# A change to a kernel

A Trainium2 kernel in Tile. Each change is traced through the code before it is run; then its result is given, and at the end why.

## The inputs

From the reference program:

~~~python
D_MODEL = 1024
BATCH = 1
SEQ = 512
DEPTH = 1
N_META = 16
HGRN_DK = 128
HGRN_HEADS = D_MODEL // HGRN_DK
HGRN_DV = D_MODEL // HGRN_HEADS
HGRN_WIDTH = HGRN_HEADS * HGRN_DK
CHUNK = 64
POOL_WINDOWS = (2, 4, 8, 16)
POOL_GROUPS = len(POOL_WINDOWS)
POOL_GROUP_DIM = 128
POOL_WIDTH = POOL_GROUPS * POOL_GROUP_DIM
D_FF = -(-8 * D_MODEL // (3 * 256)) * 256
EPS = 1e-6
SPLIT_SIZES = (HGRN_WIDTH, HGRN_WIDTH, HGRN_HEADS * HGRN_DV, HGRN_HEADS * HGRN_DV,
               POOL_WIDTH, D_MODEL, D_MODEL)
SPLIT_POINTS = tuple(int(v) for v in np.cumsum(SPLIT_SIZES)[:-1])
IN_WIDTH = int(sum(SPLIT_SIZES))
kernel_name = "hgrn2_pool_gated_hybrid"
_drawn_inputs = setup_inputs
def setup_inputs(seed: int = 0) -> dict:
    key = jax.random.key(seed)
    ks = jax.random.split(key, 17)
    f32 = jnp.float32
    def w(k, shape, fan_in):
        return jax.random.normal(k, shape, f32) * (fan_in ** -0.5)
    def gain(k, shape):
        return 1.0 + 0.02 * jax.random.normal(k, shape, f32)
    return {
        "x": jax.random.normal(ks[0], (BATCH, SEQ, D_MODEL), f32),
        "meta_tokens": jax.random.normal(ks[1], (N_META, D_MODEL), f32),
        "norm_mix_g": gain(ks[2], (DEPTH, D_MODEL)),
        "w_in": w(ks[3], (DEPTH, D_MODEL, IN_WIDTH), D_MODEL),
        "lb_raw": 0.5 * jax.random.normal(ks[4], (DEPTH + 1, HGRN_WIDTH), f32),
        "hgrn_norm_g": gain(ks[5], (DEPTH, HGRN_DV)),
        "pool_w": w(ks[6], (DEPTH, POOL_GROUPS, POOL_GROUP_DIM, POOL_GROUP_DIM), POOL_GROUP_DIM),
        "pool_scale": gain(ks[7], (DEPTH, POOL_WIDTH)),
        "w_branch_a": w(ks[8], (DEPTH, HGRN_HEADS * HGRN_DV, D_MODEL), HGRN_HEADS * HGRN_DV),
        "w_branch_b": w(ks[9], (DEPTH, POOL_WIDTH, D_MODEL), POOL_WIDTH),
        "w_out": w(ks[10], (DEPTH, D_MODEL, D_MODEL), D_MODEL),
        "norm_ffn_g": gain(ks[11], (DEPTH, D_MODEL)),
        "w_ffn_gate": w(ks[12], (DEPTH, D_MODEL, D_FF), D_MODEL),
        "w_ffn_up": w(ks[13], (DEPTH, D_MODEL, D_FF), D_MODEL),
        "w_ffn_down": w(ks[14], (DEPTH, D_FF, D_MODEL), D_FF),
        "norm_final_g": gain(ks[15], (D_MODEL,)),
    }
def setup_inputs(seed=0):
    import zlib
    import numpy as np
    out = dict(_drawn_inputs(seed))
    spreads = {}
    factors = {'meta_tokens': 2.872,
     'norm_mix_g': 4.128,
     'lb_raw': 3.059,
     'hgrn_norm_g': 23.577,
     'pool_scale': 22.086,
     'norm_ffn_g': 15.952,
     'norm_final_g': 8.171}
    for name, (base, spread) in spreads.items():
        noise = np.random.default_rng([zlib.crc32(name.encode()), seed]).standard_normal(out[name].shape)
        drawn = base * np.exp(spread * noise) if base else spread * noise
        out[name] = __import__('jax').numpy.asarray(drawn.astype(out[name].dtype))
    for name, factor in factors.items():
        out[name] = (out[name] * factor).astype(out[name].dtype)
    return out
~~~

## The kernel

This version passes the check below.

~~~python
from contextlib import ExitStack
import concourse.bass as bass
import concourse.tile as tile
from concourse import mybir
from concourse.masks import make_identity
from concourse._compat import with_exitstack
F32 = mybir.dt.float32
F32R = mybir.dt.float32r
I32 = mybir.dt.int32
AF = mybir.ActivationFunctionType
ALU = mybir.AluOpType
AX = mybir.AxisListType
P = 128
D = 1024
T = 512
NM = 16
TT = T + NM
TR = 576
KT = D // P
NH = 8
NG = 4
NC = T // P
POOL = 512
DFF = 2816
NF = DFF // P
EPS = 1e-6
O_Q, O_F, O_I, O_OG, O_P, O_GA, O_GB = 0, 1024, 2048, 3072, 4096, 4608, 5632
def f32(ap):
    return ap.bitcast(F32)
@with_exitstack
def hybrid_layer(ctx: ExitStack, tc: tile.TileContext, x, meta_tokens, norm_mix_g, w_in, lb_raw,
                 hgrn_norm_g, pool_w, pool_scale, w_branch_a, w_branch_b, w_out, norm_ffn_g,
                 w_ffn_gate, w_ffn_up, w_ffn_down, norm_final_g, out):
    nc = tc.nc
    cst = ctx.enter_context(tc.tile_pool(name="cst", bufs=1))
    wp = ctx.enter_context(tc.tile_pool(name="wp", bufs=3))
    big = ctx.enter_context(tc.tile_pool(name="big", bufs=1))
    g4 = ctx.enter_context(tc.tile_pool(name="g4", bufs=22))
    sm = ctx.enter_context(tc.tile_pool(name="sm", bufs=2))
    psm = ctx.enter_context(tc.tile_pool(name="psm", bufs=5, space=bass.MemoryType.PSUM))
    psh = ctx.enter_context(tc.tile_pool(name="psh", bufs=3, space=bass.MemoryType.PSUM))
    w_in = w_in[0]
    w_branch_a, w_branch_b, w_out = w_branch_a[0], w_branch_b[0], w_out[0]
    w_ffn_gate, w_ffn_up, w_ffn_down = w_ffn_gate[0], w_ffn_up[0], w_ffn_down[0]
    def g4t(name, dt=F32, shape=(P, 1024)):
        return g4.tile(list(shape), dt, tag="g4", name=name)
    def t5(name, cols=T):
        return sm.tile([P, TT], F32, tag="t5", name=name, bufs=8)[:, 0:cols]
    def bank(pool, name):
        return pool.tile([P, 512], F32, tag=pool.name, name=name)
    xt = []
    for c in range(NC):
        t = g4t(f"x{c}")
        xt.append(t)
    xm = g4t("xm")
    gmb = g4t("gmb")
    prow = cst.tile([32, P], F32, name="prow")
    pw = cst.tile([P, 4, P], F32, name="pw")
    def load_x(c):
        nc.sync.dma_start(xt[c], x[0, c * P:(c + 1) * P, :])
    ident = cst.tile([P, P], F32, name="ident")
    make_identity(nc, ident)
    mhalf = cst.tile([P, 4], F32, name="mhalf")
    nc.gpsimd.memset(mhalf, -0.5)
    mask = cst.tile([P, 5, 16], F32, name="mask")
    ones = cst.tile([P, 32], F32, name="ones")
    nc.vector.memset(ones, 1.0)
    maski = mask.bitcast(I32)
    def make_masks():
        for m, (h, step, hi) in enumerate(((1, 2, 0), (1, 2, 1), (2, 4, 1), (4, 8, 3), (8, 16, 7))):
            wide = sm.tile([P, 4, 16], F32, tag="mw", name=f"mw{m}", bufs=1)
            nc.gpsimd.memset(wide, 1.0)
            v = wide.rearrange("p c (b h) -> p c b h", h=h)
            for op_lo in (True, False):
                nc.gpsimd.affine_select(out=v, in_=v, compare_op=ALU.is_ge, fill=0.0, base=0 if op_lo else hi,
                                        pattern=[[-32, 4], [-step, 16 // h], [0, h]] if op_lo else
                                        [[32, 4], [step, 16 // h], [0, h]],
                                        channel_multiplier=1 if op_lo else -1)
            nc.vector.reduce_sum(mask[:, m, :], wide.rearrange("p c b -> p b c"), axis=AX.X)
    class Weights:
        def __init__(self):
            self.src, self.raw, self.parts, self.used = [], [], [], 0
        def add(self, src, kt, cols):
            self.src.append((src, kt, cols))
        def load(self, n):
            while len(self.raw) < min(n, len(self.src)):
                i = len(self.raw)
                src, kt, cols = self.src[i]
                raw = wp.tile([P, kt, cols], F32, tag="wr", name=f"wr{i}")
                nc.sync.dma_start(raw, src.rearrange("(k p) c -> p k c", p=P))
                self.raw.append(raw)
        def split(self, n):
            n = min(n, len(self.src))
            self.load(n)
            while len(self.parts) < n:
                self.high()
                self.low()
        def high(self):
            i = len(self.parts)
            _, kt, cols = self.src[i]
            h = wp.tile([P, kt, cols], F32R, tag="wh", name=f"wh{i}")
            nc.scalar.copy(out=h, in_=self.raw[i])
            self.parts.append([h])
        def low(self, eng=nc.vector):
            i = len(self.parts) - 1
            _, kt, cols = self.src[i]
            l = wp.tile([P, kt, cols], F32R, tag="wl", name=f"wl{i}")
            eng.tensor_sub(l, self.raw[i], f32(self.parts[i][0]))
            self.parts[i].append(l)
        def get(self, ahead=1):
            i = self.used
            self.used += 1
            self.split(i + 1 + ahead)
            self.load(i + 3 + ahead)
            return self.parts[i]
    W = Weights()
    def add_rows(w, rows, c0, cols, kn):
        for r in range(0, rows, kn * P):
            W.add(w[r:r + kn * P, c0:c0 + cols], kn, cols)
    def mm3(ps, sh, sl, mh, ml, first=True, last=True):
        nc.tensor.matmul(ps, sh, mh, start=first, stop=False)
        nc.tensor.matmul(ps, sh, ml, start=False, stop=False)
        nc.tensor.matmul(ps, sl, mh, start=False, stop=last)
    def rstd_of(ss, n, dim, name, rows=P):
        r = sm.tile([P, 4], F32, tag="rstd", name=name, bufs=6)
        nc.gpsimd.tensor_scalar(out=r[:rows, :n], in0=ss[:rows], scalar1=1.0 / dim, scalar2=EPS,
                                op0=ALU.mult, op1=ALU.add)
        nc.gpsimd.tensor_tensor(out=r[:rows, :n], in0=r[:rows, :n], in1=mhalf[:rows, :n], op=ALU.pow)
        return r
    def add_branch_b(j):
        add_rows(w_in, D, O_GB + j * 256, 256, 4)
        add_rows(w_branch_b, POOL, j * 256, 256, 4)
    def add_group(g):
        for o in (O_F, O_I, O_Q):
            add_rows(w_in, D, o + g * 256, 256, 4)
    add_group(0)
    for j in range(2):
        add_rows(w_in, D, O_P + j * 256, 256, 4)
    add_group(1)
    add_branch_b(0)
    add_branch_b(1)
    add_group(2)
    add_branch_b(2)
    add_group(3)
    add_branch_b(3)
    for j in range(4):
        add_rows(w_in, D, O_OG + j * 256, 256, 4)
    for j in range(4):
        add_rows(w_in, D, O_GA + j * 256, 256, 4)
        add_rows(w_branch_a, D, j * 256, 256, 4)
    for half in range(2):
        add_rows(w_out, D, half * 512, 512, 2)
    for j in range(NF // 2):
        add_rows(w_ffn_gate, D, j * 256, 256, 4)
        add_rows(w_ffn_up, D, j * 256, 256, 4)
    for half in range(2):
        add_rows(w_ffn_down, DFF, half * 512, 512, 2)
    nTh = big.tile([P, KT, TR], F32R, tag="bigA", name="nTh")
    nTl = big.tile([P, KT, TR], F32R, tag="bigB", name="nTl")
    def squares(src, rows, name):
        sq = g4t(f"sq_{name}")
        ss = sm.tile([P, 1], F32, tag="ss", name=f"ss_{name}", bufs=4)
        nc.scalar.activation(sq[:rows], src[:rows], AF.Square, accum_out=ss[:rows])
        return rstd_of(ss, 1, D, f"r_{name}", rows)
    def scale_rows(src, r, rows, gb, name):
        n = g4t(f"n_{name}")
        for q in range(2):
            qs = slice(q * 512, (q + 1) * 512)
            nc.vector.scalar_tensor_tensor(out=n[:rows, qs], in0=src[:rows, qs], scalar=r[:rows, 0:1],
                                           in1=gb[:rows, qs], op0=ALU.mult, op1=ALU.mult)
        return n
    def norm_rows(src, rows, gb, name):
        return scale_rows(src, squares(src, rows, name), rows, gb, name)
    def transposes(n, rows, name, q, pool=psh):
        ps = bank(pool, f"tp_{name}{q}")
        for j in range(4):
            k = 4 * q + j
            nc.tensor.transpose(ps[:, j * P:j * P + rows], n[:rows, k * P:(k + 1) * P],
                                ident[:rows, :rows])
        return ps.rearrange("p (k t) -> p k t", t=P)[:, :, :rows]
    def high_part(v, rows, th, col, q):
        nc.scalar.copy(out=th[:, 4 * q:4 * q + 4, col:col + rows], in_=v)
    def low_part(v, rows, th, tl, col, q):
        nc.vector.tensor_sub(tl[:, 4 * q:4 * q + 4, col:col + rows], v,
                             f32(th[:, 4 * q:4 * q + 4, col:col + rows]))
    def to_feature_major(n, rows, th, tl, col, name):
        for q in range(2):
            v = transposes(n, rows, name, q)
            high_part(v, rows, th, col, q)
            low_part(v, rows, th, tl, col, q)
    load_x(0)
    nc.sync.dma_start(gmb, norm_mix_g[0].partition_broadcast(P))
    load_x(1)
    W.load(1)
    nc.sync.dma_start(prow[0:16], lb_raw.rearrange("l (h p) -> (l h) p", p=P))
    nc.sync.dma_start(prow[16:20], pool_scale.rearrange("l (h p) -> (l h) p", p=P))
    nc.sync.dma_start(prow[20:21], hgrn_norm_g)
    nc.sync.dma_start(prow[21:29], norm_mix_g.rearrange("l (h p) -> (l h) p", p=P))
    load_x(2)
    W.load(2)
    nc.sync.dma_start(xm[:NM], meta_tokens)
    load_x(3)
    W.load(3)
    nc.sync.dma_start(pw, pool_w[0].rearrange("g c d -> c g d"))
    par = cst.tile([P, 93], F32, name="par")
    lmx = cst.tile([P, 8], F32, name="lmx")
    le = cst.tile([P, 16], F32, name="le")
    lb = cst.tile([P, 8], F32, name="lb")
    oml = cst.tile([P, 8], F32, name="oml")
    pscale = par[:, 16:20]
    hgain = par[:, 20:21]
    def load_parameters():
        pps = bank(psm, "pps")
        nc.tensor.transpose(pps[:, 0:29], prow[0:29, :], ident[0:29, 0:29])
        nc.vector.tensor_copy(par[:, 0:29], pps[:, 0:29])
    def parameters():
        nc.vector.tensor_tensor(lmx, par[:, 0:8], par[:, 8:16], ALU.max)
        nc.vector.tensor_sub(le[:, 0:8], par[:, 0:8], lmx)
        nc.vector.tensor_sub(le[:, 8:16], par[:, 8:16], lmx)
        nc.scalar.activation(le, le, AF.Exp)
        nc.vector.tensor_add(oml, le[:, 0:8], le[:, 8:16])
        nc.vector.reciprocal(oml, oml)
        nc.vector.tensor_mul(lb, le[:, 0:8], oml)
        nc.vector.tensor_scalar(out=oml, in0=lb, scalar1=-1.0, scalar2=1.0, op0=ALU.mult, op1=ALU.add)
    NT = lambda k: (nTh[:, k, 0:TT], nTl[:, k, 0:TT])
    def pair(hs, ls):
        def f(k):
            ts = slice((k % 2) * T, (k % 2 + 1) * T)
            return hs[k // 2][:, ts], ls[k // 2][:, ts]
        return f
    def product(name, mov, nk, done, cuts=((0, T),)):
        pss = [[bank(psm, f"pj_{name}{j}{i}")[:, 0:b - a] for i, (a, b) in enumerate(cuts)] for j in range(2)]
        for k0 in range(0, nk, 4):
            wh, wl = W.get()
            for j in range(2):
                js = slice(j * P, (j + 1) * P)
                for k in range(4):
                    mh, ml = mov(k0 + k)
                    for ps, (a, b) in zip(pss[j], cuts):
                        mm3(ps, wh[:, k, js], wl[:, k, js], mh[:, a:b], ml[:, a:b],
                            k0 + k == 0, k0 + k == nk - 1)
                    yield
                if k0 + 4 == nk:
                    done(j, pss[j])
    CUT = 256
    METAS = ((0, CUT), (CUT, TT))
    oT = [None] * NG
    grp = [None] * NG
    def load_group(g, first=False):
        F, kk, qq = g4t(f"F{g}"), g4t(f"k{g}"), g4t(f"q{g}")
        Fm = sm.tile([P, 2, NM], F32, tag="Fm", name=f"Fm{g}")
        km = sm.tile([P, 2, NM], F32, tag="km", name=f"km{g}")
        vt = big.tile([P, D], F32, tag=f"tok{g}", name=f"v{g}")
        vm = sm.tile([NM, 2 * P], F32, tag="vm", name=f"vm{g}")
        grp[g] = F, kk, qq, Fm, km, vt, vm
        def f_done(hh, ps):
            hd = 2 * g + hh
            p0, p1 = ps
            fv = F[:, hh * T:(hh + 1) * T]
            nc.scalar.activation(fv[:, 0:CUT], p0, AF.Sigmoid)
            nc.scalar.activation(fv[:, CUT:T], p1[:, 0:T - CUT], AF.Sigmoid)
            nc.scalar.activation(Fm[:, hh, :], p1[:, T - CUT:TT - CUT], AF.Sigmoid)
            for t, o in ((fv, kk[:, hh * T:(hh + 1) * T]), (Fm[:, hh, :], km[:, hh, :])):
                nc.vector.tensor_scalar(out=t, in0=t, scalar1=oml[:, hd:hd + 1],
                                        scalar2=lb[:, hd:hd + 1], op0=ALU.mult, op1=ALU.add)
                nc.vector.tensor_scalar(out=o, in0=t, scalar1=-1.0, scalar2=1.0,
                                        op0=ALU.mult, op1=ALU.add)
        if first:
            yield from first_product(f_done)
        else:
            yield from product(f"f{g}", NT, KT, f_done, METAS)
        vT = []
        def v_done(hh, ps):
            t = t5(f"vT{g}{hh}", TT)
            nc.scalar.copy(out=t[:, 0:CUT], in_=ps[0])
            nc.scalar.copy(out=t[:, CUT:TT], in_=ps[1])
            vT.append(t)
        yield from product(f"v{g}", NT, KT, v_done, METAS)
        def q_done(hh, ps):
            sg = t5(f"sgq{g}{hh}")
            nc.scalar.activation(sg, ps[0], AF.Sigmoid)
            nc.vector.tensor_mul(qq[:, hh * T:(hh + 1) * T], ps[0], sg)
        for i, _ in enumerate(product(f"q{g}", NT, KT, q_done)):
            yield
            if i in (4, 5):
                pt = bank(psh, f"pvt{g}{i}")
                for c2 in range(2):
                    for hh in range(2):
                        c = 2 * (i - 4) + c2
                        nc.tensor.transpose(pt[:, c2 * 256 + hh * P:c2 * 256 + (hh + 1) * P],
                                            vT[hh][:, c * P:(c + 1) * P], ident)
                nc.scalar.copy(out=vt[:, (i - 4) * 512:(i - 3) * 512], in_=pt)
            elif i == 6:
                pt = bank(psh, f"pvm{g}")
                for hh in range(2):
                    nc.tensor.transpose(pt[:NM, hh * P:(hh + 1) * P], vT[hh][:, T:TT], ident)
                nc.vector.tensor_copy(vm, pt[:NM, 0:2 * P])
    def first_product(done):
        pss = [[bank(psm, f"pj_f0{j}{i}")[:, 0:b - a] for i, (a, b) in enumerate(METAS)] for j in range(2)]
        order = {mybir.EngineType.PE, mybir.EngineType.Activation, mybir.EngineType.DVE, mybir.EngineType.Pool}
        mk = tc.manual_schedule(engines=order)
        mk.__enter__()
        warm = bank(psh, "warm")
        for i in range(30):
            nc.tensor.transpose(warm[:, 0:P], ident, ident)
        def hl(v, rows, col, q):
            high_part(v, rows, nTh, col, q)
            low_part(v, rows, nTh, nTl, col, q)
        def part(i, b, passes=range(3)):
            a, e = METAS[i]
            h, l = W.parts[b]
            for p in passes:
                for j in range(2):
                    js = slice(j * P, (j + 1) * P)
                    for k in range(4):
                        mh, ml = NT(4 * b + k)
                        nc.tensor.matmul(pss[j][i], (h, l, h)[p][:, k, js], (mh, mh, ml)[p][:, a:e],
                                         start=b == 0 and p == 0 and k == 0, stop=b == 1 and p == 2 and k == 3)
        r0 = squares(xt[0], P, "x0")
        r1 = squares(xt[1], P, "x1")
        n0 = scale_rows(xt[0], r0, P, gmb, "x0")
        v00 = transposes(n0, P, "x0", 0)
        v01 = transposes(n0, P, "x0", 1)
        high_part(v00, P, nTh, 0, 0)
        high_part(v01, P, nTh, 0, 1)
        n1 = scale_rows(xt[1], r1, P, gmb, "x1")
        low_part(v00, P, nTh, nTl, 0, 0)
        low_part(v01, P, nTh, nTl, 0, 1)
        W.high()
        W.low(nc.gpsimd)
        hl(transposes(n1, P, "x1", 0), P, P, 0)
        hl(transposes(n1, P, "x1", 1), P, P, 1)
        r2 = squares(xt[2], P, "x2")
        load_parameters()
        part(0, 0)
        W.high()
        W.low()
        n2_ = scale_rows(xt[2], r2, P, gmb, "x2")
        r3 = squares(xt[3], P, "x3")
        rm = squares(xm, NM, "m")
        part(0, 1, (0, 1))
        n3 = scale_rows(xt[3], r3, P, gmb, "x3")
        nm_ = g4t("n_m")
        nc.vector.tensor_scalar(out=nm_[:NM], in0=xm[:NM], scalar1=rm[:NM, 0:1], scalar2=None, op0=ALU.mult)
        v20 = transposes(n2_, P, "x2", 0)
        v21 = transposes(n2_, P, "x2", 1)
        high_part(v20, P, nTh, 2 * P, 0)
        high_part(v21, P, nTh, 2 * P, 1)
        part(0, 1, (2,))
        mt = g4t("mt")[:, 0:KT * NM].rearrange("p (k t) -> p k t", t=NM)
        tm = bank(psh, "tp_m").rearrange("p (k t) -> p k t", t=NM)[:, 0:KT, :]
        for k in range(KT):
            nc.tensor.transpose(tm[:, k, :], nm_[:NM, k * P:(k + 1) * P], ident[:NM, :NM])
        nc.vector.tensor_tensor(mt, tm, par[:, 21:29].unsqueeze(2).to_broadcast([P, KT, NM]), ALU.mult)
        nc.scalar.copy(out=nTh[:, :, T:TT], in_=mt)
        low_part(v20, P, nTh, nTl, 2 * P, 0)
        low_part(v21, P, nTh, nTl, 2 * P, 1)
        hl(transposes(n3, P, "x3", 0), P, 3 * P, 0)
        hl(transposes(n3, P, "x3", 1), P, 3 * P, 1)
        nc.vector.tensor_sub(nTl[:, :, T:TT], mt, f32(nTh[:, :, T:TT]))
        parameters()
        W.high()
        W.low()
        part(1, 0)
        part(1, 1)
        W.used = 2
        W.load(5)
        for j in range(2):
            done(j, pss[j])
        make_masks()
        mk.__exit__(None, None, None)
        yield
    def halves(ap, h):
        v = ap.rearrange("p (b two h) -> p b two h", two=2, h=h)
        return v[:, :, 0, :], v[:, :, 1, :]
    def totals(t, h, n, out):
        a, b = halves(t, 1)
        nc.vector.tensor_mul(out, a[:, :, 0], b[:, :, 0])
    def widen(t, h, k, q=None):
        a, b = halves(t, 1)
        if q is not None:
            q1 = halves(q, h)[1]
            nc.vector.tensor_tensor(q1, q1, a.to_broadcast(list(q1.shape)), ALU.mult)
        k0 = halves(k, h)[0]
        nc.vector.tensor_tensor(k0, k0, b.to_broadcast(list(k0.shape)), ALU.mult)
    def hgrn(g):
        F, kk, qq, Fm, km, vt, vm = grp[g]
        scT, Q, tt = g4t(f"scT{g}"), g4t(f"Q{g}"), g4t(f"tt{g}")
        tot = {1: F}
        off = 0
        for h in (2, 4, 8, 16, 32, 64, 128):
            tot[h] = tt[:, off:off + 1024 // h]
            off += 1024 // h
        nc.vector.tensor_mul(Q, qq, F)
        M2 = g4t(f"M2{g}").rearrange("p (w c) -> p w c", c=32)
        dS = t5(f"dS{g}", 256).rearrange("p (i c) -> p i c", c=32)
        E = t5(f"E{g}")
        qe, qo = halves(qq, 1)
        ke = halves(kk, 1)[0]
        nc.vector.tensor_mul(E, qe[:, :, 0], ke[:, :, 0])
        nc.scalar.copy(out=M2[:, :, 0:16], in_=qo[:, :, 0].rearrange("p (w b) -> p w b", b=16))
        totals(F, 1, 1024, tot[2])
        kmf = km.rearrange("p a m -> p (a m)")
        tm = Fm.rearrange("p a m -> p (a m)")
        for h in (1, 2, 4, 8):
            widen(tm, h, kmf)
            if h < 8:
                t2 = sm.tile([P, 16 // h], F32, tag="tm", name=f"tm{g}_{h}")
                totals(tm, h, 32 // h, t2)
                tm = t2
        yield
        sc4 = scT.rearrange("p (i c) -> p i c", c=P)
        nc.gpsimd.memset(scT, 0.0)
        wins = [(i, c) for i in range(8) for c in range(4)]
        def masked(m, h):
            return maski[:, m, :].rearrange("p (b h) -> p b h", h=h).unsqueeze(1).to_broadcast([P, 8, 16 // h, h])
        for h in (1, 2, 4, 8, 16, 32, 64):
            ps = bank(psh, f"psc{g}_{h}")
            if h == 1:
                for c in range(4):
                    nc.tensor.matmul(ps[32 * c:32 * c + 32, 0:P], ones, E.rearrange(
                        "p (i w b) -> p i w b", i=8, w=4)[:, :, c, :], start=True, stop=True)
            elif h <= 8:
                n = 32 if h == 2 else 16
                for i, c in wins:
                    o = (4 * i + c) * 32
                    mv = M2[:, 4 * i + c, :] if h == 2 else halves(Q[:, o:o + 32], h)[1]
                    nc.tensor.matmul(ps[32 * c:32 * c + 32, i * n:(i + 1) * n], kk[:, o:o + 32], mv,
                                     start=True, stop=True)
            else:
                m = min(h, 32)
                for i in range(8):
                    for b in range(0, P, 2 * h):
                        o = i * P + b
                        for a in range(0, h, m):
                            nc.tensor.matmul(ps[b + a:b + a + m, i * h:(i + 1) * h], kk[:, o + a:o + a + m],
                                             Q[:, o + h:o + 2 * h], start=True, stop=True)
            if h == 4:
                pk = bank(psh, f"pkm{g}")
                for hh in range(2):
                    nc.tensor.transpose(pk[:NM, hh * P:(hh + 1) * P], km[:, hh, :], ident)
                kmT = sm.tile([NM, 2 * P], F32, tag="kmT", name=f"kmT{g}", bufs=1)
                nc.vector.tensor_copy(kmT, pk[:NM, 0:2 * P])
            if h == 16:
                pS = bank(psh, f"pS{g}")
                for hh in range(2):
                    hs = slice(hh * P, (hh + 1) * P)
                    nc.tensor.matmul(pS[:, hs], kmT[:, hs], vm[:, hs], start=True, stop=True)
                S = sm.tile([P, 2 * P], F32, tag="S", name=f"S{g}_0", bufs=5)
                nc.vector.tensor_copy(S, pS[:, 0:2 * P])
                Ss = [S]
            widen(tot[h], h, kk, Q)
            if h > 1:
                totals(tot[h], h, 1024 // h, tot[2 * h])
            if h == 1:
                nc.scalar.copy(out=M2[:, :, 16:32].rearrange("p w (b h) -> p w b h", h=2),
                               in_=halves(Q, 2)[1].rearrange("p (w b) h -> p w b h", b=8))
                nc.vector.tensor_tensor(dS[:, :, 0:32:2], ps[:, 0:P].rearrange("p (i b) -> p i b", i=8),
                                        mask[:, 0, :].unsqueeze(1).to_broadcast([P, 8, 16]), ALU.mult)
            elif h <= 8:
                v = ps[:, 0:256 if h == 2 else P].rearrange("p (i c) -> p i c", i=8)
                if h == 2:
                    nc.vector.tensor_tensor(dS[:, :, 1:32:2], v[:, :, 0:16],
                                            mask[:, 1, :].unsqueeze(1).to_broadcast([P, 8, 16]), ALU.mult)
                    v = v[:, :, 16:32]
                nc.vector.copy_predicated(
                    dS.rearrange("p i (b two h) -> p i b two h", two=2, h=h)[:, :, :, 1, :],
                    masked({2: 2, 4: 3, 8: 4}[h], h), v.rearrange("p i (b h) -> p i b h", h=h))
                if h == 8:
                    for c in range(4):
                        nc.scalar.copy(out=sc4[32 * c:32 * c + 32, :, 32 * c:32 * c + 32],
                                       in_=dS[32 * c:32 * c + 32])
            else:
                for b in range(0, P, 2 * h):
                    nc.scalar.copy(out=sc4[b:b + h, :, b + h:b + 2 * h],
                                   in_=ps[b:b + h, 0:8 * h].rearrange("p (i c) -> p i c", i=8))
            yield
        khT = g4t(f"khT{g}")
        pt = [bank(psh, f"pkt{g}_{i}") for i in range(2)]
        for c in range(3):
            for hh in range(2):
                nc.tensor.transpose(pt[c // 2][:, (c % 2) * 256 + hh * P:(c % 2) * 256 + (hh + 1) * P],
                                    kk[:, hh * T + c * P:hh * T + (c + 1) * P], ident)
        nc.scalar.copy(out=khT[:, 0:512], in_=pt[0])
        nc.scalar.copy(out=khT[:, 512:768], in_=pt[1][:, 0:256])
        yield
        pU = [bank(psh, f"pU{g}_{i}") for i in range(2)]
        for c in range(3):
            for hh in range(2):
                nc.tensor.matmul(pU[c // 2][:, (c % 2) * 256 + hh * P:(c % 2) * 256 + (hh + 1) * P],
                                 khT[:, c * 256 + hh * P:c * 256 + (hh + 1) * P],
                                 vt[:, c * 256 + hh * P:c * 256 + (hh + 1) * P], start=True, stop=True)
        for c in range(3):
            S2 = sm.tile([P, 2 * P], F32, tag="S", name=f"S{g}_{c + 1}", bufs=5)
            for hh in range(2):
                hs = slice(hh * P, (hh + 1) * P)
                e = hh * 4 + c
                nc.vector.scalar_tensor_tensor(
                    out=S2[:, hs], in0=Ss[c][:, hs], scalar=tot[128][:, e:e + 1],
                    in1=pU[c // 2][:, (c % 2) * 256 + hh * P:(c % 2) * 256 + (hh + 1) * P],
                    op0=ALU.mult, op1=ALU.add)
            Ss.append(S2)
        yield
        on = g4t(f"on{g}")
        for cp in range(2):
            po = bank(psh, f"po{g}_{cp}")
            for c2 in range(2):
                c = 2 * cp + c2
                for hh in range(2):
                    dst = po[:, c2 * 256 + hh * P:c2 * 256 + (hh + 1) * P]
                    ts = slice(hh * T + c * P, hh * T + (c + 1) * P)
                    nc.tensor.matmul(dst, Q[:, ts], Ss[c][:, hh * P:(hh + 1) * P], start=True, stop=False)
                    nc.tensor.matmul(dst, scT[:, ts], vt[:, c * 256 + hh * P:c * 256 + (hh + 1) * P],
                                     start=False, stop=True)
            sq = t5(f"osq{g}_{cp}")
            nc.scalar.activation(sq, po, AF.Square)
            ss = sm.tile([P, 4], F32, tag="oss", name=f"oss{g}_{cp}")
            nc.vector.reduce_sum(ss, sq.rearrange("p (i e) -> p i e", e=P), axis=AX.X)
            r = rstd_of(ss, 4, P, f"or{g}_{cp}")
            nc.vector.tensor_tensor(on[:, cp * 512:(cp + 1) * 512].rearrange("p (i e) -> p i e", e=P),
                                    po.rearrange("p (i e) -> p i e", e=P),
                                    r[:, 0:4].unsqueeze(2).to_broadcast([P, 4, P]), ALU.mult)
        yield
        og = g4t(f"oT{g}")
        for hh in range(2):
            pt = bank(psh, f"pot{g}_{hh}")
            for c in range(4):
                nc.tensor.transpose(pt[:, c * P:(c + 1) * P], on[:, c * 256 + hh * P:c * 256 + (hh + 1) * P], ident)
            nc.scalar.activation(og[:, hh * T:(hh + 1) * T], pt, AF.Copy, scale=hgain)
        oT[g] = og
    ybh, ybl, mB = [None] * 2, [None] * 2, [None] * 4
    pls = [None] * 4
    def pool_sums(i):
        def p_done(j, ps):
            g = 2 * i + j
            win = 2 << g
            p0, p1 = ps
            u = t5(f"u{g}", TT)
            nc.scalar.copy(out=u[:, NM:NM + CUT], in_=p0)
            nc.scalar.copy(out=u[:, NM + CUT:TT], in_=p1[:, 0:T - CUT])
            nc.scalar.copy(out=u[:, 0:NM], in_=p1[:, T - CUT:TT - CUT])
            s, lo = u, 0
            for e in range(g + 1):
                st = 1 << e
                lo2 = lo + st if e < g else NM
                s2 = t5(f"us{g}_{e}", TT)
                nc.vector.tensor_add(s2[:, lo2:TT], s[:, lo2:TT], s[:, lo2 - st:TT - st])
                s, lo = s2, lo2
            pl = t5(f"pl{g}")
            nc.vector.scalar_tensor_tensor(out=pl, in0=s[:, NM:TT], scalar=1.0 / win, in1=u[:, NM:TT],
                                           op0=ALU.mult, op1=ALU.subtract)
            pls[g] = pl
        yield from product(f"p{i}", NT, KT, p_done, METAS)
    def pool_mix(i):
        ybh[i], ybl[i] = g4t(f"ybh{i}", F32R), g4t(f"ybl{i}", F32R)
        for j in range(2):
            g = 2 * i + j
            py = bank(psm, f"py{g}")
            nc.tensor.matmul(py, pw[:, g, :], pls[g], start=True, stop=True)
            yh = ybh[i][:, j * T:(j + 1) * T]
            nc.scalar.activation(yh, py, AF.Copy, scale=pscale[:, g:g + 1])
            nc.vector.scalar_tensor_tensor(out=ybl[i][:, j * T:(j + 1) * T], in0=py,
                                           scalar=pscale[:, g:g + 1], in1=f32(yh),
                                           op0=ALU.mult, op1=ALU.subtract)
            yield
    def gates(name):
        sgs = []
        def done(i, ps):
            sg = t5(f"sg{name}{i}")
            nc.scalar.activation(sg, ps[0], AF.Sigmoid)
            sgs.append(sg)
        return sgs, done
    def branch_b(j):
        sgs, done = gates(f"b{j}")
        yield from product(f"gb{j}", NT, KT, done)
        mB[j] = g4t(f"mB{j}")
        yield from product(f"b{j}", pair(ybh, ybl), 4, lambda i, ps: nc.vector.tensor_mul(
            mB[j][:, i * T:(i + 1) * T], ps[0], sgs[i]))
    yah, yal = [None] * 4, [None] * 4
    def gate_a(j):
        yah[j], yal[j] = g4t(f"yah{j}", F32R), g4t(f"yal{j}", F32R)
        def done(i, ps):
            sg, ya = t5(f"sgo{j}{i}"), t5(f"ya{j}{i}")
            ts = slice(i * T, (i + 1) * T)
            nc.scalar.activation(sg, ps[0], AF.Sigmoid)
            nc.vector.tensor_mul(ya, ps[0], sg)
            nc.vector.tensor_mul(ya, ya, oT[j][:, ts])
            nc.scalar.copy(out=yah[j][:, ts], in_=ya)
            nc.vector.tensor_sub(yal[j][:, ts], ya, f32(yah[j][:, ts]))
        yield from product(f"og{j}", NT, KT, done)
    def chain(*gens):
        for s in gens:
            yield from s
    def run(gen):
        for _ in gen:
            pass
    def weave(a, b, n):
        for _ in a:
            for _ in range(n):
                next(b, None)
        run(b)
    run(load_group(0, True))
    weave(hgrn(0), chain(pool_sums(0), pool_sums(1), pool_mix(0), load_group(1)), 7)
    weave(hgrn(1), chain(pool_mix(1), branch_b(0), branch_b(1), load_group(2)), 9)
    weave(hgrn(2), chain(branch_b(2), load_group(3)), 6)
    weave(hgrn(3), chain(branch_b(3), gate_a(0), gate_a(1), gate_a(2)), 6)
    run(gate_a(3))
    mh, ml = [None] * 4, [None] * 4
    def merge(j):
        sgs, done = gates(f"a{j}")
        yield from product(f"ga{j}", NT, KT, done)
        mh[j], ml[j] = g4t(f"mh{j}", F32R), g4t(f"ml{j}", F32R)
        def a_done(i, ps):
            ts = slice(i * T, (i + 1) * T)
            m = t5(f"m{j}{i}")
            nc.vector.tensor_mul(m, ps[0], sgs[i])
            nc.vector.tensor_add(m, m, mB[j][:, ts])
            nc.scalar.copy(out=mh[j][:, ts], in_=m)
            nc.vector.tensor_sub(ml[j][:, ts], m, f32(mh[j][:, ts]))
        yield from product(f"a{j}", pair(yah, yal), KT, a_done)
    for j in range(4):
        run(merge(j))
    def token_major(nk, st, evac, name, together=3, cut=False):
        nb = nk // 2
        for half in range(2):
            halved = cut and half == 1
            ps = [bank(psm, f"p{name}{half}_{c}") for c in range(NC)]
            p2 = bank(psh, f"p{name}_h") if halved else None
            def part(c, b, w, ends=None):
                if ends is None and halved and c == NC - 1:
                    part(c, b, w, (0, 256))
                    part(c, b, w, (256, 512))
                    return
                a, e = ends or (0, 512)
                pt = (p2 if a > 0 else ps[c])[:, 0:e - a]
                for k in range(2):
                    kk = 2 * b + k
                    sh, sl = st(kk)
                    cs = slice(c * P, (c + 1) * P)
                    first, last = kk == 0, kk == nk - 1
                    nc.tensor.matmul(pt, sh[:, cs], w[0][:, k, a:e], start=first, stop=False)
                    nc.tensor.matmul(pt, sh[:, cs], w[1][:, k, a:e], start=False, stop=False)
                    nc.tensor.matmul(pt, sl[:, cs], w[0][:, k, a:e], start=False, stop=last)
            nl = together if half == 1 else 1
            for b in range(nb - nl):
                w = W.get()
                for c in range(NC):
                    part(c, b, w)
            ws = [W.get(min(1, nl - 1 - i)) for i in range(nl)]
            for c in range(NC):
                if halved and c == NC - 1:
                    for a, pt in ((0, ps[c]), (256, p2)):
                        for i in range(nl):
                            part(c, nb - nl + i, ws[i], (a, a + 256))
                        evac(half, c, pt, a, a + 256)
                    break
                for i in range(nl):
                    part(c, nb - nl + i, ws[i])
                evac(half, c, ps[c])
    h1, xr = [], []
    for c in range(NC):
        t = g4t(f"xr{c}")
        nc.sync.dma_start(t, x[0, c * P:(c + 1) * P, :])
        xr.append(t)
        h1.append(big.tile([P, D], F32, tag=f"tok{c}", name=f"h1_{c}"))
    gfb = g4t("gfb")
    nc.sync.dma_start(gfb, norm_ffn_g[0].partition_broadcast(P))
    n2h = big.tile([P, KT, T], F32R, tag="bigA", name="n2h")
    n2l = big.tile([P, KT, T], F32R, tag="bigB", name="n2l")
    n2 = [None] * NC
    def ev_out(half, c, ps):
        hs = slice(half * 512, (half + 1) * 512)
        nc.vector.tensor_add(h1[c][:, hs], ps, xr[c][:, hs])
        if half == 1:
            n2[c] = norm_rows(h1[c], P, gfb, f"h{c}")
            if c > 0:
                to_feature_major(n2[c - 1], P, n2h, n2l, (c - 1) * P, f"h{c - 1}")
    token_major(KT, pair(mh, ml), ev_out, "o")
    N2 = lambda k: (n2h[:, k, :], n2l[:, k, :])
    hidh, hidl = [], []
    for j in range(NF // 2):
        sgs = []
        def g_done(i, ps):
            sg = t5(f"sf{j}{i}")
            nc.scalar.activation(sg, ps[0], AF.Silu)
            sgs.append(sg)
        if j == 0:
            ws = [W.get(1 - i) for i in range(2)]
            pss = [bank(psm, f"pj_fg0{i}") for i in range(2)]
            for a in (0, 256):
                if a:
                    to_feature_major(n2[3], P, n2h, n2l, 3 * P, "h3")
                for i in range(2):
                    for k in range(KT):
                        w, cs = ws[k // 4], slice(i * P, (i + 1) * P)
                        mv, lv = N2(k)
                        mm3(pss[i][:, a:a + 256], w[0][:, k % 4, cs], w[1][:, k % 4, cs],
                            mv[:, a:a + 256], lv[:, a:a + 256], k == 0, k == KT - 1)
            for i in range(2):
                g_done(i, [pss[i]])
        else:
            run(product(f"fg{j}", N2, KT, g_done))
        hidh.append(g4t(f"hidh{j}", F32R))
        hidl.append(g4t(f"hidl{j}", F32R))
        def u_done(i, ps):
            ts = slice(i * T, (i + 1) * T)
            hv = t5(f"hv{j}{i}")
            nc.vector.tensor_mul(hv, ps[0], sgs[i])
            nc.scalar.copy(out=hidh[j][:, ts], in_=hv)
            nc.vector.tensor_sub(hidl[j][:, ts], hv, f32(hidh[j][:, ts]))
        run(product(f"fu{j}", N2, KT, u_done))
    gnb = big.tile([P, D], F32, tag="bigA", name="gnb")
    nc.sync.dma_start(gnb, norm_final_g.partition_broadcast(P))
    fss = [cst.tile([P, 3], F32, name=f"fss{c}") for c in range(NC)]
    def finish(c, i):
        ss = sm.tile([P, 1], F32, tag="ss", name=f"fs{c}", bufs=4)
        nc.vector.tensor_add(ss, fss[c][:, 0:1], fss[c][:, i:i + 1])
        r = rstd_of(ss, 1, D, f"fr{c}")
        for q in range(2):
            qs = slice(q * 512, (q + 1) * 512)
            if q == 0 and c == NC - 1:
                nc.scalar.activation(h1[c][:, qs], h1[c][:, qs], AF.Copy, scale=r[:, 0:1])
            else:
                nc.vector.scalar_tensor_tensor(out=h1[c][:, qs], in0=h1[c][:, qs], scalar=r[:, 0:1],
                                               in1=gnb[:, qs], op0=ALU.mult, op1=ALU.mult)
            nc.sync.dma_start(out[0, c * P:(c + 1) * P, qs], h1[c][:, qs])
    def ev_down(half, c, ps, a=0, e=512):
        hs = slice(half * 512 + a, half * 512 + e)
        nc.vector.tensor_add(h1[c][:, hs], ps[:, 0:e - a], h1[c][:, hs])
        sq = t5(f"fsq{half}{c}{a}", e - a)
        i = 0 if half == 0 else 1 if a == 0 else 2
        nc.scalar.activation(sq, h1[c][:, hs], AF.Square, accum_out=fss[c][:, i:i + 1])
        if half == 0:
            if c == NC - 1:
                nc.vector.tensor_mul(h1[c][:, 0:512], h1[c][:, 0:512], gnb[:, 0:512])
        elif c < NC - 2:
            finish(c, 1)
        elif c == NC - 1 and a == 0:
            finish(c - 1, 1)
            nc.vector.tensor_add(fss[c][:, 0:1], fss[c][:, 0:1], fss[c][:, 1:2])
        elif c == NC - 1:
            finish(c, 2)
    token_major(NF, pair(hidh, hidl), ev_down, "d", cut=True)
_INS = ['x', 'meta_tokens', 'norm_mix_g', 'w_in', 'lb_raw', 'hgrn_norm_g', 'pool_w', 'pool_scale',
        'w_branch_a', 'w_branch_b', 'w_out', 'norm_ffn_g', 'w_ffn_gate', 'w_ffn_up', 'w_ffn_down',
        'norm_final_g']
_OUTS = [((1, 512, 1024), 'float32')]
def kernel(**inputs):
    import numpy as _np
    import concourse.bacc as _bacc
    import concourse.tile as _tile
    from concourse import mybir as _mybir
    from concourse.bass_utils import run_bass_kernel_spmd as _run
    nc = _bacc.Bacc("TRN2", target_bir_lowering=False, num_devices=1)
    arrays, args = {}, []
    for name in _INS:
        a = _np.ascontiguousarray(inputs[name])
        arrays[f"in_{name}_dram"] = a
        args.append(nc.dram_tensor(f"in_{name}_dram", a.shape, _mybir.dt.from_np(a.dtype), kind="ExternalInput").ap())
    for i, (shape, dtype) in enumerate(_OUTS):
        dt = _mybir.dt.from_np(_np.dtype(dtype))
        args.append(nc.dram_tensor(f"out_{i}_dram", shape, dt, kind="ExternalOutput").ap())
    with _tile.TileContext(nc) as tc:
        hybrid_layer(tc, *args)
    r = _run(nc, [arrays], core_ids=[0])
    got = tuple(r.results[0][f"out_{i}_dram"] for i in range(len(_OUTS)))
    return got[0]
~~~

## The check

Each version is built for the chip and then run in the instruction-level simulator with its race detector on. The run must end, and the outputs must be finite and agree with the reference within bounds. A version can fail by a data race, a semaphore race, a deadlock, NaN or inf, wrong values, a read of memory that it has not written, or a refusal by the build. The simulator fills memory that was never written with NaN and refuses most reads of bytes that still belong to an earlier tile. Tile gives a tile its slot at its first write; tiles of one tag take their slots in the order in which the code first writes them, while other ready work may be reordered; a deadlock over slots is found when the kernel is built.

## Change 1, to the kernel above

~~~diff
--- before.py
+++ after.py
@@ -1,4 +1,5 @@
 from contextlib import ExitStack
+from functools import partial
 import concourse.bass as bass
 import concourse.tile as tile
 from concourse import mybir
@@ -79,7 +80,7 @@
             nc.vector.reduce_sum(mask[:, m, :], wide.rearrange("p c b -> p b c"), axis=AX.X)
     class Weights:
         def __init__(self):
-            self.src, self.raw, self.parts, self.used = [], [], [], 0
+            self.src, self.raw, self.parts, self.used, self.own = [], [], [], 0, 10 ** 6
         def add(self, src, kt, cols):
             self.src.append((src, kt, cols))
         def load(self, n):
@@ -91,6 +92,8 @@
                 self.raw.append(raw)
         def split(self, n):
             n = min(n, len(self.src))
+            if len(self.parts) <= self.own:
+                n = min(n, self.own)
             self.load(n)
             while len(self.parts) < n:
                 self.high()
@@ -151,6 +154,8 @@
     for half in range(2):
         add_rows(w_out, D, half * 512, 512, 2)
     for j in range(NF // 2):
+        if j == 1:
+            W.own = len(W.src)
         add_rows(w_ffn_gate, D, j * 256, 256, 4)
         add_rows(w_ffn_up, D, j * 256, 256, 4)
     for half in range(2):
@@ -668,28 +673,150 @@
     n2h = big.tile([P, KT, T], F32R, tag="bigA", name="n2h")
     n2l = big.tile([P, KT, T], F32R, tag="bigB", name="n2l")
     n2 = [None] * NC
+    BQ = [[None] * 2 for _ in range(2)]
+    def norm2(c):
+        for q in range(2):
+            if c % 2 == 0:
+                BQ[q][c // 2] = g4t(f"bq{q}{c // 2}").rearrange("p (k t) -> p k t", t=256)
+            v = transposes(n2[c], P, f"h{c}", q)
+            high_part(v, P, n2h, c * P, q)
+            low_part(v, P, n2h, n2l, c * P, q)
+            nc.scalar.copy(out=BQ[q][c // 2][:, :, (c % 2) * P:(c % 2 + 1) * P], in_=v)
     def ev_out(half, c, ps):
         hs = slice(half * 512, (half + 1) * 512)
         nc.vector.tensor_add(h1[c][:, hs], ps, xr[c][:, hs])
         if half == 1:
             n2[c] = norm_rows(h1[c], P, gfb, f"h{c}")
             if c > 0:
-                to_feature_major(n2[c - 1], P, n2h, n2l, (c - 1) * P, f"h{c - 1}")
+                norm2(c - 1)
     token_major(KT, pair(mh, ml), ev_out, "o")
     N2 = lambda k: (n2h[:, k, :], n2l[:, k, :])
-    hidh, hidl = [], []
+    hv = []
+    TH, TL = [None] * 4, [None] * 4
+    def combinations():
+        flat = lambda ap: ap.rearrange("p k t -> p (k t)")
+        b11, b12, b21, b22 = (flat(BQ[q][t]) for q in range(2) for t in range(2))
+        raw = [g4t(f"T{i}") for i in range(4)]
+        for i, (a, b) in ((0, (b12, b11)), (1, (b22, raw[0])), (2, (b22, b12)), (3, (b21, raw[1]))):
+            nc.vector.tensor_sub(raw[i], a, b)
+        for i in (1, 0, 2, 3):
+            h, l = g4t(f"Th{i}", F32R), g4t(f"Tl{i}", F32R)
+            nc.scalar.copy(out=h, in_=raw[i])
+            nc.vector.tensor_sub(l, raw[i], f32(h))
+            TH[i], TL[i] = (t.rearrange("p (k t) -> p k t", t=256) for t in (h, l))
+    def quarter(q, t):
+        return lambda k: (n2h[:, 4 * q + k, t * 256:(t + 1) * 256], n2l[:, 4 * q + k, t * 256:(t + 1) * 256])
+    def combined(i):
+        return lambda k: (TH[i][:, k, :], TL[i][:, k, :])
+    def operands(u, b):
+        made = {}
+        def tiles(x):
+            h = wp.tile([P, 2, 4, P], F32R, tag="wh", name=f"uh{u}{x}")
+            l = wp.tile([P, 2, 4, P], F32R, tag="wl", name=f"ul{u}{x}")
+            made[x] = h, l
+            return h, l
+        cols = lambda i, j: W.raw[b + i][:, :, j * P:(j + 1) * P]
+        def sums(x):
+            if x == 1:
+                made["s"] = s = g4t(f"s21_{u}").rearrange("p (i k c) -> p i k c", i=2, c=P)
+                nc.vector.tensor_add(s[:, 1], cols(0, 1), cols(1, 1))
+                nc.vector.tensor_sub(s[:, 0], s[:, 1], cols(0, 0))
+            elif x == 2:
+                made["d"] = s = g4t(f"s34_{u}").rearrange("p (i k c) -> p i k c", i=2, c=P)
+                nc.vector.tensor_sub(s[:, 0], cols(0, 0), cols(0, 1))
+                nc.vector.tensor_sub(s[:, 1], cols(1, 0), made["s"][:, 0])
+                W.load(b + 4)
+        def sources(x):
+            h, l = made[x]
+            if x == 0:
+                return [(h[:, i], l[:, i], cols(i, 0)) for i in range(2)]
+            if x == 3:
+                return [(h[:, 0], l[:, 0], cols(1, 1))]
+            return [(h, l, made["s" if x == 1 else "d"])]
+        def high(x):
+            if x == 0:
+                W.load(b + 2)
+            tiles(x)
+            for h, l, v in sources(x):
+                nc.scalar.copy(out=h, in_=v)
+        def low(x):
+            for h, l, v in sources(x):
+                nc.vector.tensor_sub(l, v, f32(h))
+            if x == 3:
+                W.parts += [None, None]
+                W.used = b + 2
+                W.load(b + 5)
+        return [(partial(sums, x), partial(high, x), partial(low, x)) for x in range(4)], made
+    def unit(u, made, last):
+        r1, r2, r3 = bank(psm, f"r1_{u}")[:, 0:256], bank(psm, f"r2_{u}")[:, 0:256], bank(psh, f"r3_{u}")[:, 0:256]
+        keep = [t5(f"kp{u}{i}") for i in range(2)]
+        c = [t5(f"c{u}{i}") for i in range(2)]
+        L, R = slice(0, 256), slice(256, 512)
+        def p(x, i, ps, mov, first):
+            h, l = made[x]
+            for k in range(4):
+                mh, ml = mov(k)
+                for n, (w, m) in enumerate(((h, mh), (h, ml), (l, mh))):
+                    nc.tensor.matmul(ps, w[:, i, k, :], m, start=first and k + n == 0, stop=k == 3 and n == 2,
+                                     skip_group_check=True)
+        def y0():
+            p(0, 0, r1, quarter(0, 0), True)
+            nc.scalar.copy(out=keep[0][:, L], in_=r1)
+            p(0, 1, r2, quarter(1, 0), True)
+            nc.vector.tensor_add(c[0][:, L], r2, keep[0][:, L])
+        def y1():
+            p(1, 0, r1, combined(1), False)
+            nc.scalar.copy(out=keep[0][:, R], in_=r1)
+            p(1, 1, r3, combined(0), True)
+            nc.scalar.copy(out=keep[1][:, L], in_=r3)
+        def y2():
+            p(2, 0, r1, combined(2), False)
+            nc.scalar.copy(out=keep[1][:, R], in_=r1)
+            p(2, 1, r3, quarter(1, 1), False)
+            nc.vector.tensor_add(c[0][:, R], r3, keep[0][:, R])
+            nc.vector.tensor_add(c[1][:, R], keep[1][:, R], keep[1][:, L])
+        def y3():
+            p(3, 0, r1, combined(3), False)
+            last(r1, c)
+        return [y0, y1, y2, y3]
+    def plain(u, b, last):
+        made, pss = {}, []
+        def high(i):
+            W.load(b + i + 1)
+            W.high()
+            made[i] = W.parts[b + i]
+        def low(i):
+            W.low()
+            W.used = b + i + 1
+            W.load(b + i + 4)
+        def use(i):
+            def f():
+                if i == 0:
+                    pss.extend(bank(psm, f"pu{u}{j}") for j in range(2))
+                wh, wl = made[i]
+                for j in range(2):
+                    for k in range(4):
+                        mv, lv = N2(4 * i + k)
+                        mm3(pss[j], wh[:, k, j * P:(j + 1) * P], wl[:, k, j * P:(j + 1) * P], mv, lv,
+                            i + k == 0, i == 1 and k == 3)
+                if i == 1:
+                    last(pss)
+            return f
+        return [(lambda: None, partial(high, i), partial(low, i)) for i in range(2)], [use(0), use(1)]
+    steps = []
     for j in range(NF // 2):
         sgs = []
         def g_done(i, ps):
             sg = t5(f"sf{j}{i}")
             nc.scalar.activation(sg, ps[0], AF.Silu)
             sgs.append(sg)
+        hv.append(g4t(f"hv{j}") if j == 0 else None)
         if j == 0:
             ws = [W.get(1 - i) for i in range(2)]
             pss = [bank(psm, f"pj_fg0{i}") for i in range(2)]
             for a in (0, 256):
                 if a:
-                    to_feature_major(n2[3], P, n2h, n2l, 3 * P, "h3")
+                    norm2(3)
                 for i in range(2):
                     for k in range(KT):
                         w, cs = ws[k // 4], slice(i * P, (i + 1) * P)
@@ -698,17 +825,54 @@
                             mv[:, a:a + 256], lv[:, a:a + 256], k == 0, k == KT - 1)
             for i in range(2):
                 g_done(i, [pss[i]])
+            run(product(f"fu{j}", N2, KT, lambda i, ps: nc.vector.tensor_mul(
+                hv[0][:, i * T:(i + 1) * T], ps[0], sgs[i])))
+            combinations()
+            continue
+        def g_last(r1, c, sgs=sgs):
+            nc.scalar.activation(c[0], c[0], AF.Silu)
+            nc.scalar.activation(c[1][:, 0:256], r1, AF.Silu)
+            nc.scalar.activation(c[1][:, 256:512], c[1][:, 256:512], AF.Silu)
+            sgs.extend(c)
+        def u_last(r1, c, j=j, sgs=sgs):
+            hv[j] = g4t(f"hv{j}")
+            nc.vector.tensor_mul(hv[j][:, 0:T], c[0], sgs[0])
+            nc.vector.tensor_mul(hv[j][:, T + 256:2 * T], c[1][:, 256:512], sgs[1][:, 256:512])
+            nc.vector.tensor_mul(hv[j][:, T:T + 256], r1, sgs[1][:, 0:256])
+        def u_plain(pss, j=j, sgs=sgs):
+            hv[j] = g4t(f"hv{j}")
+            for i in range(2):
+                nc.vector.tensor_mul(hv[j][:, i * T:(i + 1) * T], pss[i], sgs[i])
+        b = W.own + 4 * (j - 1)
+        makes, made = operands(f"g{j}", b)
+        steps += zip(makes, unit(f"g{j}", made, g_last))
+        if True:
+            makes, made = operands(f"u{j}", b + 2)
+            steps += zip(makes, unit(f"u{j}", made, u_last))
         else:
-            run(product(f"fg{j}", N2, KT, g_done))
+            steps += zip(*plain(f"u{j}", b + 2, u_plain))
+    mk = tc.manual_schedule(engines={mybir.EngineType.PE, mybir.EngineType.Activation, mybir.EngineType.DVE})
+    mk.__enter__()
+    def prepare(n, what):
+        if n < len(steps):
+            steps[n][0][what]()
+    for n in range(-3, len(steps)):
+        prepare(n + 3, 0)
+        for what in (1, 2):
+            if n + 2 >= 0:
+                prepare(n + 2, what)
+        if n + 2 >= len(steps):
+            W.split(len(W.parts) + 1)
+        if n >= 0:
+            steps[n][1]()
+    mk.__exit__(None, None, None)
+    hidh, hidl = [], []
+    for j in range(NF // 2):
         hidh.append(g4t(f"hidh{j}", F32R))
-        hidl.append(g4t(f"hidl{j}", F32R))
-        def u_done(i, ps):
-            ts = slice(i * T, (i + 1) * T)
-            hv = t5(f"hv{j}{i}")
-            nc.vector.tensor_mul(hv, ps[0], sgs[i])
-            nc.scalar.copy(out=hidh[j][:, ts], in_=hv)
-            nc.vector.tensor_sub(hidl[j][:, ts], hv, f32(hidh[j][:, ts]))
-        run(product(f"fu{j}", N2, KT, u_done))
+        hidl.append(g4t(f"hidl{j}", F32R) if j < NF // 2 - 1 else
+                    big.tile([P, 1024], F32R, tag="bigB", name=f"hidl{j}"))
+        nc.scalar.copy(out=hidh[j], in_=hv[j])
+        nc.vector.tensor_sub(hidl[j], hv[j], f32(hidh[j]))
     gnb = big.tile([P, D], F32, tag="bigA", name="gnb")
     nc.sync.dma_start(gnb, norm_final_g.partition_broadcast(P))
     fss = [cst.tile([P, 3], F32, name=f"fss{c}") for c in range(NC)]
~~~

### Trace

1. The diff, hunk by hunk.
- Imports `partial`.
- `Weights` gains `own`; `split` caps `n` at `own` while `len(self.parts) <= self.own`.
- `W.own` is the source index of the gate block of j = 1.
- `norm2` replaces `to_feature_major`; adds four `bq` tiles (tag g4, bufs=22), a third reader of the psh transpose bank.
- `combinations`: T0..T3, Th0..3, Tl0..3, all g4.
- `operands`: wh/wl tiles [P,2,4,128], `s21`, `s34` in g4, own `W.load` calls on tag wr (bufs=3).
- `unit`: banks r1, r2 (psm, 5), r3 (psh, 3); keep, c in t5 (bufs=8).
- `plain` is dead under `if True`.
- A manual schedule of 80 steps on PE, ACT, DVE; `hv{j}` in g4.
- After it, hidh/hidl are split from `hv`; `hidl10` goes to bigB.

2. Algebra. a11 = cols(0,0), a12 = cols(1,0), a21 = cols(0,1), a22 = cols(1,1). s[:,1] = S1 = a21+a22, s[:,0] = S2 = S1−a11, d0 = S3 = a11−a21, d1 = S4 = a12−S2. T0 = b12−b11, T1 = b22−T0, T2 = b22−b12, and `(3, (b21, raw[1]))` gives b21−T1. y0: P1 = a11·b11 in r1, c0L = P1 + a12·b21, the top-left block. y1: r1 = P1 + S2·T1 = U2, r3 = S1·T0 = P5. y2: r1 = U2 + S3·T2 = U3; r3 = P5 + S4·b22; c0R = U2+P5+P3; c1R = U3+P5. y3: r1 = U3 + a22·(b21−T1), the bottom-left block. This is the Winograd form with the sign of the last term folded into T3, and the four blocks are right.

3. PSUM bits. Does a later start clear r1 mid-chain? `start=first and k + n == 0` is true once each for r1, r2, r3, which are separate tiles in separate banks. The Trainium skill, page "PSUM — Partial Sum Buffer", states that the last-matmul flag leaves the bits set and that a synchronised read of a partial sum is allowed; it warns that a second first-matmul in the same bank clears them, which no line issues here. Accumulation after `nc.scalar.copy(out=keep[0][:, L], in_=r1)` stands.

4. Operands. `tensor_add(c[0][:, L], r2, keep[0][:, L])` and the `tensor_mul` with r1 have one PSUM input each. `h[:,1]` for x = 3 is unwritten, and `p(3, 0, ...)` reads only index 0. `BQ[q][c//2]` columns 0:128 come from even c, 128:256 from odd c; `norm2(3)` precedes `combinations()`. All legal and written before use.

5. Tag wr, unit at b. sums(1) reads raw b, b+1; sums(2) loads up to b+3; low(3) frees b+1 and loads up to b+4. Raw b+3 takes the slot of raw b, last read in sums(2) and low(0), both already written by then. Raw b+4 follows low(3). For the first unit `get` of `fu0` has loaded up to own+2. Three live at most.

6. Tags wh/wl. At n the code prepares step n+2, then uses step n: tiles n, n+1, n+2, and n−1 was read out at the previous trip. Three of three. At n = 78 and 79 `W.split(len(W.parts) + 1)` makes one down block each; `len(parts)` = own+40 lifts the cap. At 78: tiles 78, 79, D0. At 79: 79, D0, D1. Fits exactly.

7. Tag t5. Gate unit: kp0, c0 (y0), kp1 (y1), c1 (y2). Up unit: four more while gate c0, c1 stay until `u_last`; gate keeps are dead after y2. Peak 6 of 8. psm holds r1, r2 of one unit at a time, psh one r3.

8. Tag g4 on entry to the loop. xr, gfb, mh/ml, n2, sq are finished. `bq` and raw T are released once `combinations` ends. During it: hv0, 4 bq, 4 T, then up to 8 Th/Tl as bq and T drain, at most 17. Left for the loop: Th/Tl 8, read until the last unit, and hv0.

9. Tag g4 in the loop. `hv[j]` has its only readers in the final loop, after `mk.__exit__`. Units u = 0..19 own steps 4u..4u+3; hv j is written at step 8(j−1)+7. `s21_u` is written at n = 4u−2; `s34_u` at n = 4u−1, and sums(2) reads `made["s"][:, 0]`; high/low(1) run just after at the same n; s34 is last read at n = 4u. So two s tiles at n = 4u−1. At n = 7: s21_g2, s34_g2 written, then hv1: at most 8+2+2 = 12. Middle, n = 39: 8 + hv0..5 + 2 = 16. n = 71: 8 + hv0..9 + 2 = 20. Last, n = 75: s21_u10, s34_u10 with 18: 20. n = 79: no s tile, hv10: 8+11 = 19. Under 22 throughout.

10. Tag g4 in the final split. After y3 of the last unit Th/Tl are free: 11 hv live. Trip j writes hidh j and hidl j, then frees hv j. Before trip j: 11−j + 2j = 11+j; at the write of hidl j: 13+j. j = 0: 13. j = 5: 18. j = 9: 22, exactly the pool. After it hv9 is released: 21. j = 10: hidh10 makes 22, and hidl10 goes to `tag="bigB"`, so no 23rd slot is asked. If early trips are hoisted before the loop ends, the 3 free slots go to hidh0, hidl0, then hv0 returns; first writes follow code order, so hv10 already has its slot before hidh0, and no loop tile is starved.

11. bigB and bigA. n2l is last read by `quarter(1, 1)` in y2 of the last unit, step 78; hidl10, 4096 bytes, fits the slot sized by nTl and waits for that release. gnb waits on n2h the same way. Neither is needed by the loop.

12. Engine neighbours under the manual order. At n = 79 ACT splits D1 into the wh slot of step 78, whose matmuls were issued one trip earlier and need nothing later. D1's raw is index own+41; low(3) of the last unit (b = own+38) loads to own+42. `W.used = b + 2` = own+40 points `token_major` at D0. In the down phase `W.get()` splits and the final copies share ACT and DVE outside the manual order; wh waits on matmuls needing hidh, and hidh slots depend only on hv reads, so no cycle forms. The lines of `manual_schedule` and of `skip_group_check` are not printed.

13. Precision and space. Sums are fp32, then split high/low, three products each; the extra cancellation is a small factor on fp32 rounding. The tolerance is not printed. New wh/wl tiles are 2·4·128·4 = 4096 bytes, equal to the old ones; bufs are unchanged, so SBUF and PSUM totals hold.

14. Weighing. No certain fault appeared. The riskiest place is the g4 pool at 22 of 22 in trips 9 and 10, closed by `big.tile([P, 1024], F32R, tag="bigB", ...)`; next the accumulation into r1 after a read, closed by the single `start`. Residual chances are a slot deadlock at build, a refusal of the resumed groups, or the tolerance. The forecast is a pass.

Verdict before the run: it passes the check (chance of passing: 70 in 100).

### Result

The version passed the check. It also gave the right result on a Trainium2 chip.

## Why change 1 passed

A near version deadlocked:

~~~text
DeadlockException: Deadlock detected!
Tile hidl10_7683 (needed by I-7685, InstTensorTensor from kernel.py::865) is waiting for a slot of tag 'g4' of pool 'g4' (bufs=22); all of that tag's slots are held by hidh0_7642, hidh10_7682, hidh1_7646, hidh2_7650, hidh3_7654, hidh4_7658, hidh5_7662, hidh6_7666, hidh7_7670, hidh8_7674, hidh9_7678, hidl0_7643, hidl1_7647, hidl2_7651, hidl3_7655, hidl4_7659, hidl5_7663, hidl6_7667, hidl7_7671, hidl8_7675, hidl9_7679, hv10_7638.
Tile wh129_8076 (needed by I-8077, InstTensorCopy from kernel.py::104) is waiting for a slot of tag 'wh' of pool 'wp' (bufs=3); all of that tag's slots are held by wh126_7962, wh127_8034, wh128_8038.
[cut]
~~~

From that version to this one (the hunks that bear on the fault; 4 others are left out):

~~~diff
--- before.py
+++ after.py
@@ -849,17 +852,24 @@
         else:
             steps += zip(*plain(f"u{j}", b + 2, u_plain))
-    AHEAD = 2
-    for n in range(AHEAD):
-        steps[n][0]()
-    for n, (_, use) in enumerate(steps):
-        if n + AHEAD < len(steps):
-            steps[n + AHEAD][0]()
-        else:
+    mk = tc.manual_schedule(engines={mybir.EngineType.PE, mybir.EngineType.Activation, mybir.EngineType.DVE})
+    mk.__enter__()
+    def prepare(n, what):
+        if n < len(steps):
+            steps[n][0][what]()
+    for n in range(-3, len(steps)):
+        prepare(n + 3, 0)
+        for what in (1, 2):
+            if n + 2 >= 0:
+                prepare(n + 2, what)
+        if n + 2 >= len(steps):
             W.split(len(W.parts) + 1)
-        use()
+        if n >= 0:
+            steps[n][1]()
+    mk.__exit__(None, None, None)
     hidh, hidl = [], []
     for j in range(NF // 2):
         hidh.append(g4t(f"hidh{j}", F32R))
-        hidl.append(g4t(f"hidl{j}", F32R))
+        hidl.append(g4t(f"hidl{j}", F32R) if j < NF // 2 - 1 else
+                    big.tile([P, 1024], F32R, tag="bigB", name=f"hidl{j}"))
         nc.scalar.copy(out=hidh[j], in_=hv[j])
         nc.vector.tensor_sub(hidl[j], hv[j], f32(hidh[j]))
~~~

The tightest place is tag g4 (`bufs=22`) in the closing split loop. Each `hv[j]` lives until its own trip, which writes hidh j and hidl j before hv j is released. At the write of hidl j, 11−j hv, j+1 hidh and j+1 hidl would be live: 13+j. That is 22 at j = 9 and 23 at j = 10.

The rule comes from the code: `tensor_sub(hidl[j], hv[j], f32(hidh[j]))` needs its output slot while both inputs hold theirs, and the other hidh/hidl stay held for the down product.

The near version took `hidl10` from g4. Its message lists 11 hidh, 10 hidl and `hv10_7638`, 22 holders, with `hidl10_7683` waiting; `hv10` is freed only by that waiting subtraction. The wait of `wh129_8076` likely follows: matmuls holding the wh slots cannot proceed without `hidl10`.

The passing version takes it from `big.tile([P, 1024], F32R, tag="bigB", ...)`. That slot is `n2l`'s, last read by `quarter(1, 1)` in y2 of the last unit, before the split loop, so g4 peaks at 22. In the original kernel `hv` was a short-lived t5 tile, leaving 22 hidh/hidl alone in g4. The bigB line without the new schedule: not run.

The trace in hindsight. The forecast was right. Step 10 decided it: its 13+j count gives 23 at j = 10, the 22 holders that the near version's message lists plus the waiting `hidl10`. Step 12 is false in "hidh slots depend only on hv reads": hidh0 is first written after hv10, whose first write needs y2 of the last unit, so only Th3 and Tl3 can still be held. While they are, 20 slots remain, and 13+j exceeds 20 from hidl8 on, so those writes, hidh9 and hidh10 among them, also need the y3 matmuls to release Th3/Tl3. For the same reason the "3 free slots" of step 10 and the 19 at n = 79 of step 9 count six Th/Tl tiles that have already been read out; both err on the safe side. No cycle follows, since those matmuls need no hidh. Steps 12 and 13 rested on unprinted matter (`manual_schedule`, `skip_group_check`, the tolerance). The pass settles the slot, refusal and tolerance doubts of step 14; the chip run confirms the resumed accumulation of step 3.

To carry over. When a change defers a high/low split so that the unsplit tiles share a pool tag with their two outputs, count live tiles at the last trip with source, high part and low part held together, and compare with `bufs`.
